# A change to a kernel

A Trainium2 kernel in Tile. Each change is traced through the code before it is run; then its result is given, and at the end why.

## The inputs

From the reference program:

~~~python
D_MODEL = 1024
BATCH = 1
SEQ = 512
DEPTH = 1
D_MIX = D_MODEL
D_CONV = D_MIX // 2
D_ATTN = D_MIX - D_CONV
HEAD_DIM = 64
N_HEADS = D_ATTN // HEAD_DIM
CONV_KERNEL = 31
DILATED_BRANCHES = ((128, 1), (512, 4), (2048, 16))
ROPE_THETA = 10000.0
N_EXPERTS = 32
TOP_K = 4
D_FF = D_MODEL
SWIGLU_LIMIT = 7.0
SWIGLU_ALPHA = 1.702
EXPERT_BLOCK = 128
LN_EPS = 1e-5
DEEPNORM_ALPHA = float((2 * DEPTH) ** 0.25)
DEEPNORM_BETA = float((8 * DEPTH) ** -0.25)
D_IN_PROJ = 2 * D_CONV + 3 * D_ATTN
kernel_name = "hymba_conformer_dilated_moe_deepnorm"
_drawn_inputs = setup_inputs
def setup_inputs(seed: int = 0) -> dict:
    key = jax.random.key(seed)
    ks = jax.random.split(key, 24)
    def nrm(k, shape, scale):
        return jax.random.normal(k, shape, jnp.float32) * scale
    L = DEPTH
    w_in = nrm(ks[2], (L, D_MODEL, D_IN_PROJ), D_MODEL ** -0.5)
    v_scale = jnp.concatenate([jnp.ones((D_IN_PROJ - D_ATTN,), jnp.float32),
                               jnp.full((D_ATTN,), DEEPNORM_BETA, jnp.float32)])
    w_in = w_in * v_scale
    positions = jnp.broadcast_to(jnp.arange(SEQ, dtype=jnp.int32), (BATCH, SEQ))
    return {
        "x": nrm(ks[0], (BATCH, SEQ, D_MODEL), 1.0),
        "positions": positions,
        "w_in": w_in,
        "conv_w": nrm(ks[3], (L, CONV_KERNEL, D_CONV), CONV_KERNEL ** -0.5),
        "conv_b": nrm(ks[4], (L, D_CONV), 0.02),
        "conv_ln_g": 1.0 + nrm(ks[5], (L, D_CONV), 0.02),
        "conv_ln_b": nrm(ks[6], (L, D_CONV), 0.02),
        "conv_pw_w": nrm(ks[7], (L, D_CONV, D_CONV), D_CONV ** -0.5 * DEEPNORM_BETA),
        "conv_pw_b": nrm(ks[8], (L, D_CONV), 0.02),
        "w_out": nrm(ks[9], (L, D_MIX, D_MODEL), D_MIX ** -0.5 * DEEPNORM_BETA),
        "ln1_g": 1.0 + nrm(ks[10], (L, D_MODEL), 0.02),
        "ln1_b": nrm(ks[11], (L, D_MODEL), 0.02),
        "router_w": nrm(ks[12], (L, D_MODEL, N_EXPERTS), D_MODEL ** -0.5),
        "router_b": nrm(ks[13], (L, N_EXPERTS), 0.01),
        "exp_w_gate": nrm(ks[14], (L, N_EXPERTS, D_MODEL, D_FF), D_MODEL ** -0.5),
        "exp_b_gate": nrm(ks[15], (L, N_EXPERTS, D_FF), 0.02),
        "exp_w_up": nrm(ks[16], (L, N_EXPERTS, D_MODEL, D_FF), D_MODEL ** -0.5),
        "exp_b_up": nrm(ks[17], (L, N_EXPERTS, D_FF), 0.02),
        "exp_w_down": nrm(ks[18], (L, N_EXPERTS, D_FF, D_MODEL), D_FF ** -0.5 * DEEPNORM_BETA),
        "exp_b_down": nrm(ks[19], (L, N_EXPERTS, D_MODEL), 0.02),
        "ln2_g": 1.0 + nrm(ks[20], (L, D_MODEL), 0.02),
        "ln2_b": nrm(ks[21], (L, D_MODEL), 0.02),
    }
def setup_inputs(seed=0):
    import zlib
    import numpy as np
    out = dict(_drawn_inputs(seed))
    spreads = {}
    factors = {'conv_b': 6.098,
     'conv_ln_g': 4.778,
     'conv_ln_b': 8.0,
     'conv_pw_b': 4.698,
     'router_b': 2.929,
     'exp_b_gate': 8.0,
     'exp_b_up': 8.0,
     'exp_b_down': 6.497,
     'ln2_g': 2.95,
     'ln2_b': 2.748}
    for name, (base, spread) in spreads.items():
        noise = np.random.default_rng([zlib.crc32(name.encode()), seed]).standard_normal(out[name].shape)
        drawn = base * np.exp(spread * noise) if base else spread * noise
        out[name] = __import__('jax').numpy.asarray(drawn.astype(out[name].dtype))
    for name, factor in factors.items():
        out[name] = (out[name] * factor).astype(out[name].dtype)
    return out
~~~

## The kernel

This version passes the check below. Parts that the changes do not touch are left out, as marked.

~~~python
import math
from contextlib import ExitStack
import concourse.bass as bass
import concourse.tile as tile
from concourse import mybir
from concourse.bass import ds
from concourse._compat import with_exitstack
F32 = mybir.dt.float32
F32R = mybir.dt.float32r
BF = mybir.dt.bfloat16
I32 = mybir.dt.int32
U32 = mybir.dt.uint32
AF = mybir.ActivationFunctionType
OP = mybir.AluOpType
AX = mybir.AxisListType
T, D, H, E, NE, TOPK = 512, 1024, 8, 64, 32, 4
TT, KT = T // 128, D // 128
DC = 512
KW = 31
EPS = 1e-5
ALPHA = float(2.0 ** 0.25)
# ... lines 22 to 24 left out
def plan():
    by = {n: [p for p in range(1, NE) if NBLK[p] == n] for n in (4, 3, 2, 1)}
    units = {4: [[p] for p in by[4]], 6: [by[3][i:i + 2] for i in range(0, len(by[3]), 2)], 2: [[p] for p in by[2]]}
    seq, work = [0], 4
    while any(units.values()):
        mean = sum(NBLK) / NE
        pick = min((n for n in units if units[n]),
                   key=lambda n: abs(work + n - mean * (len(seq) + len(units[n][0]))))
        seq += units[pick].pop(0)
        work += pick
    seq += by[1]
    rows, n = [], 0
    for p in seq:
# ... lines 38 to 44 stand in the diff
    c = np.zeros((128, CN), np.float32)
    p = np.arange(128)
# ... lines 47 to 54 stand in the diff
    c[:, C_QOFF] = p // 32 - 4
    c[:, C_P1] = p + 1
    c[:, C_EID] = p % 32
    c[:, C_KEYC] = 31 - p % 32 + BIG * (p % 32 == 0)
    c[:, C_KEYR:C_KEYR + 32] = 31 - np.arange(32) + BIG * (np.arange(32) == 0)
    c[:, C_HI:C_HI + 4] = 128 * np.arange(4)
    c[:, C_CAP:C_CAP + 32] = 32 * np.array(NBLK)
    return c
@with_exitstack
def tile_layer(ctx: ExitStack, tc: tile.TileContext, x, positions, w_in, conv_w, conv_b, conv_ln_g,
               conv_ln_b, conv_pw_w, conv_pw_b, w_out, ln1_g, ln1_b, router_w, router_b, exp_w_gate,
               exp_b_gate, exp_w_up, exp_b_up, exp_w_down, exp_b_down, ln2_g, ln2_b, cst_d, out,
               stop=None, dbg=None):
# ... lines 68 to 74 stand in the diff
    ctx.enter_context(tc.manual_schedule())
    stream, got = [], {}
    def win(name, c0):
        def f():
            t = wpool.tile([128, KT, 512], F32, name="wt")
            SP.dma_start(t, w_in[0, :, c0:c0 + 512].rearrange("(k p) f -> p k f", p=128))
            got[name] = t
        return f
    def wpw():
        t = wpool.tile([128, 4, 512], F32, name="wt")
        SP.dma_start(t, conv_pw_w[0].rearrange("(k p) f -> p k f", p=128))
        got["pw"] = t
    def wout(i):
        def f():
            t = wpool.tile([128, 4, 1024], F32, name="wt")
# ... lines 90 to 96 stand in the diff
    size = {"a": NW, "b": NWB}
    def advance(ring=None):
        if ring:
            freed[ring] += 1
        while nxt[0] < len(stream):
            r, f = stream[nxt[0]]
            if made[r] - freed[r] >= size[r]:
                break
            f()
            made[r] += 1
            nxt[0] += 1
    cst = per.tile([128, CN], F32, name="cst")
    S.dma_start(cst, cst_d)
    acc = per.tile([128, TT, D], F32, name="acc")
    for tt in range(TT):
        SP.dma_start(acc[:, tt], x[0, tt * 128:(tt + 1) * 128, :])
    advance()
# ... lines 114 to 125 stand in the diff
    fw = fr.enter_context(tc.tile_pool(name="fwork", bufs=2))
    pg = fr.enter_context(tc.tile_pool(name="pg", bufs=3, space=PSUM))
# ... lines 128 to 152 stand in the diff
    for cpart in (6.28125, 0.0019350051879882812, 3.0199159819540e-07):
# ... lines 154 to 333 stand in the diff
            V.tensor_tensor(cv[:, c], cv[:, c], rs, OP.mult)
            S.activation(u[:, c, 0:T], cv[:, c], AF.Silu, bias=cT[:, c, KW + 2:KW + 3], scale=cT[:, c, KW + 1:KW + 2])
            yield
        for o in range(4):
            ps = pg.tile([128, T], F32, name="pgt")
            for k in range(4):
# ... lines 340 to 347 stand in the diff
        st = fw.tile([128, 16], F32, name="lst")
# ... lines 349 to 356 stand in the diff
            V.scalar_tensor_tensor(z[:, c], acc[:, tt, c], ALPHA, ps, op0=OP.mult, op1=OP.add)
            V.bn_stats(st[:, hf * 6:hf * 6 + 6], z[:, c])
        V.bn_aggr(st[:, 12:14], st[:, 0:12])
        S.activation(st[:, 14:15], st[:, 13:14], AF.Sqrt, bias=epsc)
        V.reciprocal(st[:, 14:15], st[:, 14:15])
        V.scalar_tensor_tensor(z, z, st[:, 12:13], g1, op0=OP.subtract, op1=OP.mult)
        zv = z.rearrange("p (b q c) -> p q b c", b=8, q=4)
        bv = b1.rearrange("p (b q c) -> p q b c", b=8, q=4)
        for q in range(4):
            V.scalar_tensor_tensor(acc[:, tt, q * 256:(q + 1) * 256].rearrange("p (b c) -> p b c", b=8),
# ... lines 367 to 397 stand in the diff
                m = hf * 4 + j
                P.transpose(pt[:, j], acc[:, tt, m * 128:(m + 1) * 128], ident)
            if hf:
                S.activation(rT[:, 4:8], pt, AF.Copy)
            else:
                V.tensor_copy(rT[:, 0:4], pt)
        ps = pS.tile([128, 512], F32, name="ps")
        for m in range(8):
            P.matmul(ps[:, 0:NE], rT[:, m], rw[:, m], start=(m == 0), stop=(m == 7))
        L = fw.tile([128, NE], F32, name="L")
        V.tensor_tensor(L, ps[:, 0:NE], rb, OP.add)
        v8 = fw.tile([128, 8], F32, name="v8")
        V.max(v8, L)
        i8 = fw.tile([128, 8], U32, name="i8")
        V.max_index(i8, v8, L)
        sm = fw.tile([128, 16], F32, name="sm")
        V.tensor_scalar(sm[:, 0:1], v8[:, 0:1], -1.0, None, op0=OP.mult)
        S.activation(sm[:, 4:8], v8[:, 0:4], AF.Exp, bias=sm[:, 0:1], accum_out=sm[:, 1:2])
        V.tensor_copy(sm[:, 8:12], i8[:, 0:4])
# ... lines 417 to 437 stand in the diff
    for tt in range(TT):
        for _ in outp(tt):
            pass
        if tt:
            router(tt - 1)
    advance("a")
    advance("a")
    if stop == "front":
        SP.dma_start(dbg["x1"].rearrange("(t p) d -> p t d", p=128), acc)
        fr.close()
        return
    router(TT - 1)
    pc = pg.tile([128, 64], F32, name="pgt")
    for tt in range(TT):
        P.matmul(pc[:, 0:NE], onesb, MG[:, tt, 0], start=(tt == 0), stop=(tt == TT - 1))
    for tt in range(TT):
        P.matmul(pc[:, NE:NE + 1], mrep[:, tt].rearrange("p a e -> p (a e)"), onesb[:, 0:1], start=(tt == 0),
                 stop=(tt == TT - 1))
    key = fp.tile([128, 3 * NE], F32, name="key")
    V.scalar_tensor_tensor(key[:, 0:NE], pc[:, 0:NE], 32.0, cst[:, C_KEYR:C_KEYR + NE], op0=OP.mult, op1=OP.add)
    V.scalar_tensor_tensor(key[:, 64:65], pc[:, NE:NE + 1], 32.0, cst[:, C_KEYC:C_KEYC + 1], op0=OP.mult, op1=OP.add)
    V.tensor_scalar(key[:, NE:2 * NE], key[:, 0:NE], key[:, 64:65], 0.0, op0=OP.is_gt, op1=OP.add,
# ... lines 460 to 466 stand in the diff
    eidb = fp.tile([128, 1], BF, name="eidb")
    V.tensor_copy(eidb, cst[:, C_EID:C_EID + 1])
    pe = pS.tile([128, 512], F32, name="ps")
    P.matmul(pe[0:1, 0:NE], eidb[0:NE], perm[0:NE], start=True, stop=True)
    eidf = per.tile([1, NE], F32, name="eidf")
    V.tensor_copy(eidf, pe[0:1, 0:NE])
    eidi = per.tile([1, NE], I32, name="eidi")
    V.tensor_copy(eidi, eidf)
    pp = pg.tile([128, TT, 4, NE], F32, name="pgt")
# ... lines 476 to 482 stand in the diff
    for tt in range(TT):
        P.matmul(pr[:, tt], tri, mp[:, tt], start=True, stop=(tt == 0))
# ... lines 485 to 525 stand in the diff
    mw = mo.enter_context(tc.tile_pool(name="mw", bufs=2))
    gd = mo.enter_context(tc.tile_pool(name="gd", bufs=4, space=PSUM))
    cb = mo.enter_context(tc.tile_pool(name="cb", bufs=3, space=PSUM))
    sl = mo.enter_context(tc.tile_pool(name="sl", bufs=1, space=PSUM))
    iota1 = cst[:, C_IOTA1:C_IOTA1 + T]
    i1b = mw.tile([128, 128], BF, name="i1b", bufs=1)
    V.tensor_copy(i1b, cst[:, C_IOTA1:C_IOTA1 + 128])
    def expert_loads(tag, e):
        def gu_piece(c):
            def f():
                ei = e()
                t = wpool.tile([128, 2, 2, D], F32, name="wt")
                for gu, src in enumerate((exp_w_gate, exp_w_up)):
                    SP.dma_start(t[:, :, gu], src[0, ei, c * 256:(c + 1) * 256, :].rearrange(
                        "e (k p) f -> p (e k) f", p=128))
                got[tag, "gu", c] = t
            return f
        def dn_piece(c):
            def f():
                ei = e()
                t = wpb.tile([128, 4, D], F32, name="wb")
                SP.dma_start(t, exp_w_down[0, ei, c * 512:(c + 1) * 512, :].rearrange(
                    "e (k p) f -> p (e k) f", p=128))
                got[tag, "dn", c] = t
            return f
        return [("a", gu_piece(c)) for c in range(4)] + [("b", dn_piece(c)) for c in range(2)]
    def slots(g, members, rank, auxp):
        oh = mw.tile([128, TT, 128], BF, name="oh")
# ... lines 554 to 560 left out
        ps = sl.tile([128, 32], F32, name="sl")
        for tt in range(TT):
            P.matmul(ps[:, 0:2], oh[:, tt], auxp(members[0][0], tt)[:, 0:2], start=(tt == 0), stop=(tt == TT - 1))
        for p, r0, nr, b0 in members:
            for r in range(r0, r0 + nr):
                for tt in range(TT):
                    for q in range(4):
                        P.matmul(ps[q * 32:(q + 1) * 32, 4 + 5 * r:9 + 5 * r], oh[:, tt, r * 32:(r + 1) * 32], auxp(p, tt),
                                 start=(tt == 0), stop=(tt == TT - 1))
        ss = mw.tile([128, 32], F32, name="ss")
# ... lines 571 to 573 left out
        tk = mw.tile([128, 16], F32, name="tk", bufs=4)
        V.tensor_tensor(tk[:, 0:1], ss[:, 0:1], ss[:, 1:2], OP.add)
        V.tensor_tensor(tk[:, 4:4 + used], sv[:, :, 0], sv[:, :, 1], OP.add)
# ... lines 577 to 585 left out
    def xpose(st):
        st["xT"] = mw.tile([128, 4, 8, 32], F32, name="xTg")
        n = st["used"]
        V.transpose(st["xT"][:, 0:n].rearrange("p r b t -> p (r b t)"), st["xg"][:, 0:n].rearrange("p r c -> p (r c)"))
    def swiglu(st, r, ps):
# ... lines 591 to 594 left out
        sg = mw.tile([128, 256], F32, name="sg")
        V.tensor_scalar(gm, ps[:, 0], LIMIT, None, op0=OP.min)
        S.activation(sg, gm, AF.Sigmoid, scale=SALPHA)
        V.tensor_scalar(um, ps[:, 1], LIMIT, -LIMIT, op0=OP.min, op1=OP.max)
        V.scalar_tensor_tensor(um, um, 1.0, gm, op0=OP.add, op1=OP.mult)
        V.scalar_tensor_tensor(um, um, st["tk"][:, 8 + r:9 + r], sg, op0=OP.mult, op1=OP.mult)
        V.transpose(st["hT"][:, r].rearrange("p b t -> p (b t)"), um)
    def expert(tag, rows, sel, fill):
        ps = [gd.tile([128, 2, 256], F32, name="gd") for _ in rows]
# ... lines 604 to 618 left out
        units, i = [], 0
# ... lines 620 to 641 left out
        for u_, (st, r, n) in enumerate(units):
# ... lines 643 to 648 left out
            else:
                for q in range(4):
                    S.activation(y[r * 32:r * 32 + 32, q * 256:(q + 1) * 256], d[q * 32:q * 32 + 32, 0:256], AF.Copy)
    def combine(st):
        y, n = st["y"], st["used"]
        cg = mw.tile([128, T], F32R, name="cg", bufs=1)
        V.tensor_scalar(cg, iota1, st["tk"][:, 0:1], None, op0=OP.is_equal)
        if n < 4:
            V.memset(y[n * 32:128], 0.0)
        yh = mw.tile([128, D], F32R, name="yh", bufs=1)
        yl = mw.tile([128, D], F32R, name="yl", bufs=1)
        V.tensor_copy(yh, y)
        V.tensor_tensor(yl, y, yh.bitcast(F32), OP.subtract)
        for tt in range(TT):
            for hf in range(2):
                c = slice(hf * 512, (hf + 1) * 512)
                ps = cb.tile([128, 512], F32, name="cb")
                P.matmul(ps, cg[:, tt * 128:(tt + 1) * 128], yh[:, c], start=True, stop=False)
                P.matmul(ps, cg[:, tt * 128:(tt + 1) * 128], yl[:, c], start=False, stop=True)
                V.tensor_tensor(acc[:, tt, c], acc[:, tt, c], ps, OP.add)
            yield
    order, ngrp = plan()
    members = [[] for _ in range(ngrp)]
    for p, rows in order:
        for b, (g, r) in enumerate(rows):
# ... lines 674 to 676 left out
            else:
                members[g].append((p, r, 1, b))
    def place_expert(p):
        reg = []
        def f():
            if not reg:
                reg.append(SP.value_load(eidi[0:1, p:p + 1], min_val=0, max_val=NE - 1) if p else 0)
            return ds(reg[0], 1)
        return f
    for p, rows in order:
        stream += expert_loads(p, place_expert(p))
    advance()
    GS, combs = {}, []
    def need(g):
        if g < ngrp and g not in GS:
            GS[g] = slots(g, members[g], lambda p, tt: rk1[:, tt, p:p + 1], lambda p, tt: aux[:, tt, p])
    def fill():
        while combs:
            if next(combs[0], 0) is None:
                return
            combs.pop(0)
    def last_group(i):
# ... lines 699 to 704 stand in the diff
        for g in range(last_group(i + 1) + 1):
            need(g)
        expert(p, [(GS[g], r) for g, r in rows], selr[:, p], fill)
        for g in range(last_group(i + 1) + 1):
            if "xT" not in GS[g]:
                xpose(GS[g])
        while done < ngrp and (i + 1 == NE or order[i + 1][1][0][0] > done):
            combs.append(combine(GS[done]))
            done += 1
    n_it = nc.values_load(nit[0:1, 0:1], min_val=0, max_val=64)
    while combs:
        fill()
    ctr = mw.tile([128, 1], F32, name="ctr", bufs=1)
    V.memset(ctr, 0.0)
    with tc.For_i(0, n_it, 1):
        se = mw.tile([128, 4, NE], F32, name="se", bufs=1)
        V.tensor_scalar(se[:, 0], ov[:, 1], ctr, None, op0=OP.is_le)
        V.scalar_tensor_tensor(se[:, 0], ov[:, 2], ctr, se[:, 0], op0=OP.is_gt, op1=OP.mult)
        V.tensor_scalar(se[:, 1], ov[:, 1], ctr, -128.0, op0=OP.subtract, op1=OP.mult)
        V.tensor_tensor(se[:, 1], se[:, 1], cap, OP.add)
        V.tensor_tensor(se[:, 1], se[:, 1], se[:, 0], OP.mult)
        lr = mw.tile([128, 16], F32, name="lr", bufs=1)
        V.tensor_reduce(lr[:, 0:1], se[:, 1], axis=AX.X, op=OP.add)
        t3 = mw.tile([128, 5, NE], F32, name="t3", bufs=1)
        ax = mw.tile([128, TT, 5], BF, name="ax", bufs=1)
        axf = mw.tile([128, TT, 5], F32, name="axf", bufs=1)
        for tt in range(TT):
            V.tensor_tensor(t3[:, 0], rk1[:, tt], se[:, 0], OP.mult)
            V.tensor_reduce(lr[:, 4 + tt:5 + tt], t3[:, 0], axis=AX.X, op=OP.add)
        V.tensor_scalar(lr[:, 4:8], lr[:, 4:8], lr[:, 0:1], None, op0=OP.subtract)
        for tt in range(TT):
            V.tensor_tensor(t3, aux[:, tt].rearrange("p e j -> p j e"), se[:, 0:1].to_broadcast([128, 5, NE]), OP.mult)
            V.tensor_reduce(axf[:, tt], t3, axis=AX.X, op=OP.add)
        V.tensor_copy(ax, axf)
        V.tensor_tensor(se[:, 2], perm, se[:, 0], OP.mult)
        V.tensor_reduce(lr[:, 1:2], se[:, 2], axis=AX.X, op=OP.add)
        sel = mw.tile([128, 32], BF, name="sel", bufs=1)
        V.tensor_copy(sel, lr[:, 1:2].to_broadcast([128, 32]))
        V.tensor_tensor(se[0:1, 3], eidf, se[0:1, 0], OP.mult)
        V.tensor_reduce(lr[0:1, 2:3], se[0:1, 3], axis=AX.X, op=OP.add)
        ei = mw.tile([1, 1], I32, name="ei", bufs=1)
        V.tensor_copy(ei, lr[0:1, 2:3])
        V.tensor_scalar(ctr, ctr, 1.0, None, op0=OP.add)
        reg = SP.value_load(ei[0:1, 0:1], min_val=0, max_val=NE - 1)
        st = slots(0, [(0, 0, 4, 0)], lambda p, tt: lr[:, 4 + tt:5 + tt], lambda p, tt: ax[:, tt])
# ... lines 750 to 752 left out
        stream[:] = expert_loads("loop", lambda: ds(reg, 1))
# ... lines 754 to 756 left out
        for _ in combine(st):
# ... lines 758 to 766 left out
    for tt in range(TT):
        st = mw.tile([128, 16], F32, name="lst")
        for hf in range(2):
# ... lines 770 to 784 left out
def kernel(**inputs):
# ... lines 786 to 790 left out
    def give(name, a):
        arrays[f"in_{name}_dram"] = a
        args.append(nc.dram_tensor(f"in_{name}_dram", a.shape, mybir.dt.from_np(a.dtype), kind="ExternalInput").ap())
# ... lines 794 to 796 left out
    args.append(nc.dram_tensor("out_0_dram", (1, T, D), F32, kind="ExternalOutput").ap())
# ... lines 798 to 801 left out
~~~

## The check

Each version is built for the chip and then run in the instruction-level simulator with its race detector on. The run must end, and the outputs must be finite and agree with the reference within bounds. A version can fail by a data race, a semaphore race, a deadlock, NaN or inf, wrong values, a read of memory that it has not written, or a refusal by the build. The simulator fills memory that was never written with NaN and refuses most reads of bytes that still belong to an earlier tile. Tile gives a tile its slot at its first write; tiles of one tag take their slots in the order in which the code first writes them, while other ready work may be reordered; a deadlock over slots is found when the kernel is built. The race detector takes semaphore waits and drains, with what follows from them, as order. Queue order serves between TensorE's matmuls and transposes, except in the row-tile case below; on another engine it does not order a compute instruction's write after an earlier compute instruction's read, whatever the distance. It also counts as data races, when nothing orders them, two engines on one PSUM bank and 32-partition quadrant, reads included; two matmuls from different row tiles of one tiling mode into one bank and quadrant; and two Pool instructions in which different Q7 cores both read or both write the same 16 partitions, the cores being counted from each operand's start partition. A wait on an engine's compute instruction covers its earlier compute instructions. Most reads of SBUF or PSUM bytes last written under another tensor's name are refused, padding included.

## Change 1, to the kernel above

~~~diff
--- before.py
+++ after.py
@@ -38,7 +38,7 @@
         rows.append((p, [((n + b) // 4, (n + b) % 4) for b in range(NBLK[p])]))
         n += NBLK[p]
     return rows, -(-n // 4)
-C_ID, C_MASK, C_INVF, C_TRI, C_IOTA1, C_IOTA32 = 0, 128, 640, 672, 800, 1312
+C_ID, C_MASK, C_INVF, C_SGN, C_TRI, C_IOTA1, C_IOTA32 = 0, 128, 640, 641, 672, 800, 1312
 C_QOFF, C_P1, C_EID, C_KEYC, C_KEYR, C_HI, C_CAP, CN = 1344, 1345, 1346, 1347, 1348, 1380, 1384, 1416
 def shape_constants():
     import numpy as np
@@ -47,8 +47,9 @@
     c[:, C_ID:C_ID + 128] = np.eye(128)
     dlt = p[:, None] + 384 - np.arange(512)[None, :]
     mult = ((dlt <= 128) * 1 + (dlt % 4 == 0) * 1 + (dlt % 16 == 0) * 1) * (dlt >= 0)
-    c[:, C_MASK:C_MASK + 512] = np.where(mult > 0, np.log(np.maximum(mult, 1)), -1e30)
-    c[:, C_INVF:C_INVF + 32] = 10000.0 ** (-np.arange(0, 64, 2, dtype=np.float64) / 64)
+    c[:, C_MASK:C_MASK + 512] = 8.0 * np.where(mult > 0, np.log(np.maximum(mult, 1)), -1e29)
+    c[:, C_INVF] = 10000.0 ** (-2.0 * (p % 32) / 64)
+    c[:, C_SGN] = np.where(p % 64 < 32, -1.0, 1.0)
     c[:, C_TRI:C_TRI + 128] = p[:, None] < p[None, :]
     c[:, C_IOTA1:C_IOTA1 + 512] = np.arange(1, 513)
     c[:, C_IOTA32:C_IOTA32 + 32] = np.arange(32)
@@ -68,7 +69,7 @@
     nc = tc.nc
     V, S, P, G, SP = nc.vector, nc.scalar, nc.tensor, nc.gpsimd, nc.sync
     PSUM = bass.MemoryType.PSUM
-    NW, NWB = 5, 2
+    NW, NWB = 4, 3
     per = ctx.enter_context(tc.tile_pool(name="per", bufs=1))
     wpool = ctx.enter_context(tc.tile_pool(name="wts", bufs=NW))
     dram = ctx.enter_context(tc.tile_pool(name="scr", bufs=1, space=bass.MemoryType.DRAM))
@@ -90,7 +91,7 @@
             SP.dma_start(t, w_out[0, i * 512:(i + 1) * 512, :].rearrange("(k p) f -> p k f", p=128))
             got["wo", i] = t
         return f
-    stream += [("a", f) for f in (win("gt", 512), win("a", 0), win("q", 1024), win("k", 1536),
+    stream += [("a", f) for f in (win("gt", 512), win("a", 0), win("k", 1536), win("q", 1024),
                                   win("v", 2048), wpw, wout(0), wout(1))]
     nxt = [0]
     made, freed = {"a": 0, "b": 0}, {"a": 0, "b": 0}
@@ -114,12 +115,6 @@
     def bc(ap, n):
         return bass.AP(tensor=ap.tensor, offset=ap.offset, ap=[[0, 128], [1, n]])
     ident = cst[:, C_ID:C_ID + 128]
-    identb = per.tile([128, 128], BF, name="identb")
-    V.tensor_copy(identb, ident)
-    tri = per.tile([128, 128], BF, name="tri")
-    V.tensor_copy(tri, cst[:, C_TRI:C_TRI + 128])
-    onesb = per.tile([128, 128], BF, name="onesb")
-    V.memset(onesb, 1.0)
     x1d = dram.tile([T * 4, 256], F32, name="x1d")
     fr = ExitStack()
     fp = fr.enter_context(tc.tile_pool(name="front", bufs=1))
@@ -128,25 +123,54 @@
     pS = fr.enter_context(tc.tile_pool(name="pS", bufs=2, space=PSUM))
     pT = fr.enter_context(tc.tile_pool(name="pT", bufs=2, space=PSUM))
     pO = fr.enter_context(tc.tile_pool(name="pO", bufs=1, space=PSUM))
-    cw = fp.tile([36, DC], F32, name="cw")
+    cw = fw.tile([36, DC], F32, name="sg")
     S.dma_start(cw[0:KW], conv_w[0])
     for i, v in enumerate((conv_b, conv_ln_g, conv_ln_b, conv_pw_b)):
         S.dma_start(cw[KW + i:KW + i + 1], v)
-    posi = fp.tile([128, TT], I32, name="posi")
-    S.dma_start(posi, positions[0].rearrange("(t p) -> p t", p=128))
+    posi = fw.tile([128, T], I32, name="psb")
+    S.dma_start(posi, bc(positions, T))
     rw = fp.tile([128, 8, NE], F32, name="rw")
     rsrc = router_w[0].rearrange("(h l q c) e -> l q c h e", h=2, l=4, q=4, c=32)
-    for l in range(4):
-        for q in range(4):
-            S.dma_start(rw[l * 32:(l + 1) * 32, 2 * q:2 * q + 2, :], rsrc[l, q])
     rb = fp.tile([128, NE], F32, name="rb")
-    S.dma_start(rb, bc(router_b, NE))
-    posf = fp.tile([128, TT], F32, name="posf")
-    V.tensor_copy(posf, posi)
-    rt = fw.tile([128, 4, TT, 32], F32, name="t1", bufs=1)
-    ang, kk, sn, cs = (rt[:, i] for i in range(4))
-    V.tensor_tensor(ang, cst[:, None, C_INVF:C_INVF + 32].to_broadcast([128, TT, 32]),
-                    posf[:, :, None].to_broadcast([128, TT, 32]), OP.mult)
+    xh = fw.tile([128, KT, T], F32R, name="xh", bufs=1)
+    xl = fw.tile([128, KT, T], F32R, name="xl", bufs=1)
+    def split(hi, lo, src):
+        S.activation(hi, src, AF.Copy)
+        V.tensor_tensor(lo, src, hi.bitcast(F32), OP.subtract)
+    for tt in range(TT):
+        for hf in range(2):
+            ps = pg.tile([128, 4, 128], F32, name="pgt")
+            for j in range(4):
+                k = hf * 4 + j
+                P.transpose(ps[:, j], acc[:, tt, k * 128:(k + 1) * 128], ident)
+            ix = (slice(None), slice(hf * 4, hf * 4 + 4), slice(tt * 128, (tt + 1) * 128))
+            split(xh[ix], xl[ix], ps)
+    units = [(n, c) for c in range(4) for n in ("gt", "a")] + [(n, c) for c in range(4) for n in ("k", "q", "v")]
+    WS = {}
+    def split_w(i):
+        if i < len(units):
+            n, c = units[i]
+            wh = fw.tile([128, KT, 128], F32R, name="wh")
+            wl = fw.tile([128, KT, 128], F32R, name="wl")
+            split(wh, wl, got[n][:, :, c * 128:(c + 1) * 128])
+            WS[i] = (wh, wl)
+            if c == 3:
+                advance("a")
+    def unit_mm(i):
+        wh, wl = WS.pop(i)
+        ps = pg.tile([128, T], F32, name="pgt")
+        for pas, (w, xx) in enumerate(((wh, xh), (wh, xl), (wl, xh))):
+            for k in range(KT):
+                P.matmul(ps, w[:, k], xx[:, k], start=(pas == 0 and k == 0), stop=(pas == 2 and k == KT - 1))
+            if pas < 2:
+                yield None
+        yield ps
+    split_w(0)
+    split_w(1)
+    ang = fp.tile([128, T], F32, name="cosT")
+    kk = fp.tile([128, T], F32, name="sinT")
+    V.tensor_copy(kk, posi)
+    V.tensor_scalar(ang, kk, cst[:, C_INVF:C_INVF + 1], None, op0=OP.mult)
     MAGIC = 12582912.0
     V.tensor_scalar(kk, ang, 1.0 / (2 * math.pi), MAGIC, op0=OP.mult, op1=OP.add)
     V.tensor_scalar(kk, kk, MAGIC, None, op0=OP.subtract)
@@ -154,180 +178,169 @@
         V.scalar_tensor_tensor(ang, kk, -cpart, ang, op0=OP.mult, op1=OP.add)
     PI_DN = 3.1415925
     V.tensor_scalar(ang, ang, PI_DN, -PI_DN, op0=OP.min, op1=OP.max)
-    V.scalar_tensor_tensor(kk, ang, -1.0, ang, op0=OP.mult, op1=OP.max)
-    hpi = fp.tile([128, 1], F32, name="hpi")
-    V.memset(hpi, math.pi / 2)
-    S.activation(sn, ang, AF.Sin)
-    S.activation(cs, kk, AF.Sin, bias=hpi, scale=-1.0)
-    rot = {}
-    for nm, sc in (("q", 0.125), ("k", 1.0)):
-        co = fp.tile([128, TT, E], F32, name="co" + nm)
-        si = fp.tile([128, TT, E], F32, name="si" + nm)
-        for hf in range(2):
-            V.tensor_scalar(co[:, :, hf * 32:(hf + 1) * 32], cs, sc, None, op0=OP.mult)
-            V.tensor_scalar(si[:, :, hf * 32:(hf + 1) * 32], sn, sc if hf else -sc, None, op0=OP.mult)
-        rot[nm] = (co, si)
+    hpi = fp.tile([128, 2], F32, name="hpi")
+    V.memset(hpi[:, 0:1], math.pi / 2)
+    V.memset(hpi[:, 1:2], EPS)
+    epsc = hpi[:, 1:2]
+    sinT, cosT = kk, ang
+    S.activation(sinT, ang, AF.Sin)
+    V.scalar_tensor_tensor(cosT, ang, -1.0, ang, op0=OP.mult, op1=OP.max)
+    S.activation(cosT, cosT, AF.Sin, bias=hpi[:, 0:1], scale=-1.0)
+    V.tensor_scalar(sinT, sinT, cst[:, C_SGN:C_SGN + 1], None, op0=OP.mult)
     cT = fp.tile([128, 4, 36], F32, name="cT")
     ps = pT.tile([128, 512], F32, name="pt")
     for c in range(4):
         P.transpose(ps[:, c * 36:c * 36 + 35], cw[0:35, c * 128:(c + 1) * 128], ident[0:35, 0:35])
-    S.activation(cT[:, :, 0:35], ps[:, 0:144].rearrange("p (c k) -> p c k", c=4)[:, :, 0:35], AF.Copy)
-    xT = fp.tile([128, KT, T], F32, name="xT")
-    for tt in range(TT):
-        for hf in range(2):
-            ps = pg.tile([128, 4, 128], F32, name="pgt")
-            for j in range(4):
-                k = hf * 4 + j
-                P.transpose(ps[:, j], acc[:, tt, k * 128:(k + 1) * 128], ident)
-            dst = xT[:, hf * 4:hf * 4 + 4, tt * 128:(tt + 1) * 128]
-            if hf:
-                S.activation(dst, ps, AF.Copy)
-            else:
-                V.tensor_copy(dst, ps)
+    V.tensor_copy(cT[:, :, 0:35], ps[:, 0:144].rearrange("p (c k) -> p c k", c=4)[:, :, 0:35])
     PADW = KW - 1
     u = fp.tile([128, 4, PADW + T], F32, name="u")
     V.memset(u[:, :, 0:PADW], 0.0)
     cv = fp.tile([128, 4, T], F32, name="cv")
     convq = []
-    def conv_op(c, j):
-        if j == 0:
-            V.tensor_scalar(cv[:, c], u[:, c, 0:T], cT[:, c, 0:1], cT[:, c, KW:KW + 1], op0=OP.mult,
-                            op1=OP.add)
+    def conv(n):
+        for c, j in convq[:n]:
+            if j == 0:
+                V.tensor_scalar(cv[:, c], u[:, c, 0:T], cT[:, c, 0:1], cT[:, c, KW:KW + 1], op0=OP.mult, op1=OP.add)
+            else:
+                V.scalar_tensor_tensor(cv[:, c], u[:, c, j:j + T], cT[:, c, j:j + 1], cv[:, c], op0=OP.mult, op1=OP.add)
+        del convq[:n]
+    identb = per.tile([128, 128], BF, name="identb")
+    tri = per.tile([128, 128], BF, name="tri")
+    onesb = per.tile([128, 128], BF, name="onesb")
+    ones_c = fp.tile([128, 128], F32, name="ones_c")
+    kz = [fp.tile([128, 2, T], F32, name=f"kz{i}") for i in range(2)]
+    for z in kz:
+        G.memset(z[64:128, 0], 0.0)
+        G.memset(z[0:64, 1], 0.0)
+    G.memset(onesb, 1.0)
+    G.memset(ones_c, 1.0 / DC)
+    vt = fp.tile([128, TT, DC], F32, name="vt")
+    attT = fp.tile([128, 4, T], F32, name="attT")
+    PR, QK = {}, {}
+    def post(i, ps):
+        n, c = units[i]
+        if n == "gt":
+            PR["sg"] = fw.tile([128, T], F32, name="sg")
+            S.activation(PR["sg"], ps, AF.Sigmoid)
+        elif n == "a":
+            V.tensor_tensor(u[:, c, PADW:PADW + T], ps, PR["sg"], OP.mult)
+            convq.extend((c, j) for j in range(KW))
+        elif n == "v":
+            vT = fw.tile([128, T], F32, name="sg")
+            S.activation(vT, ps, AF.Copy)
+            QK["v", c] = vT
         else:
-            V.scalar_tensor_tensor(cv[:, c], u[:, c, j:j + T], cT[:, c, j:j + 1], cv[:, c], op0=OP.mult,
-                                   op1=OP.add)
-    def conv(n):
-        for _ in range(min(n, len(convq))):
-            conv_op(*convq.pop(0))
-    for c in range(4):
-        pgt = pg.tile([128, T], F32, name="pgt")
-        for k in range(KT):
-            P.matmul(pgt, got["gt"][:, k, c * 128:(c + 1) * 128], xT[:, k], start=(k == 0), stop=(k == KT - 1))
-        sg = fw.tile([128, T], F32, name="sg")
-        S.activation(sg, pgt, AF.Sigmoid)
-        pa = pg.tile([128, T], F32, name="pgt")
-        for k in range(KT):
-            P.matmul(pa, got["a"][:, k, c * 128:(c + 1) * 128], xT[:, k], start=(k == 0), stop=(k == KT - 1))
-        V.tensor_tensor(u[:, c, PADW:PADW + T], pa, sg, OP.mult)
-        convq += [(c, j) for j in range(KW)]
-        conv(22)
-    advance("a")
-    advance("a")
-    qT = fp.tile([128, 4, T], F32, name="qT")
-    kTt = fp.tile([128, 4, T], F32, name="kTt")
-    vt = fp.tile([128, TT, DC], F32, name="vt")
-    def proj(tt):
-        tok = slice(tt * 128, (tt + 1) * 128)
-        for nm, dst in (("q", qT), ("k", kTt), ("v", None)):
-            ps = pg.tile([128, 512], F32, name="pgt")
-            for k in range(KT):
-                P.matmul(ps, xT[:, k, tok], got[nm][:, k], start=(k == 0), stop=(k == KT - 1))
-                if k == KT // 2 - 1:
-                    yield
-            if nm == "v":
-                S.activation(vt[:, tt], ps, AF.Copy)
-                yield
-                return
-            co, si = rot[nm]
-            t1 = fw.tile([128, H, E], F32, name="t1", bufs=1)
-            t2 = fw.tile([128, H, E], F32, name="t2", bufs=1)
-            pv = ps.rearrange("p (h e) -> p h e", h=H)
-            V.tensor_tensor(t1, pv, co[:, tt:tt + 1, :].to_broadcast([128, H, E]), OP.mult)
-            V.tensor_tensor(t2[:, :, 0:32], pv[:, :, 32:64],
-                            si[:, tt:tt + 1, 0:32].to_broadcast([128, H, 32]), OP.mult)
-            V.tensor_tensor(t2[:, :, 32:64], pv[:, :, 0:32],
-                            si[:, tt:tt + 1, 32:64].to_broadcast([128, H, 32]), OP.mult)
-            V.tensor_tensor(t1, t1, t2, OP.add)
-            yield
-            pt = pT.tile([128, 4, 128], F32, name="pt")
-            for j in range(4):
-                P.transpose(pt[:, j], t1[:, 2 * j:2 * j + 2, :].rearrange("p h e -> p (h e)"), ident)
-            S.activation(dst[:, :, tok], pt, AF.Copy)
-            yield
-    def att(tt):
-        n = (tt + 1) * 128
-        tok = slice(tt * 128, n)
-        mask = cst[:, C_MASK + (3 - tt) * 128:C_MASK + 512]
-        po = pO.tile([128, 4, 128], F32, name="po")
+            sw = fw.tile([128, T], F32, name="sg")
+            for q in range(4):
+                S.activation(sw[q * 32:(q + 1) * 32], ps[(q ^ 1) * 32:(q ^ 1) * 32 + 32], AF.Copy)
+            t1 = fw.tile([128, T], F32, name="qr" if n == "q" else "psb")
+            V.tensor_tensor(t1, ps, cosT, OP.mult)
+            V.tensor_tensor(sw, sw, sinT, OP.mult)
+            if n == "q":
+                V.tensor_tensor(t1, t1, sw, OP.add)
+                QK["q", c] = t1
+            else:
+                for h in range(2):
+                    r = slice(h * 64, h * 64 + 64)
+                    V.tensor_tensor(kz[c % 2][r, h], t1[r], sw[r], OP.add)
+    def v_tok(c):
+        vT = QK.pop(("v", c))
+        pt = pT.tile([128, 4, 128], F32, name="pt")
+        for j in range(4):
+            P.transpose(pt[:, j], vT[:, j * 128:(j + 1) * 128], ident)
+        S.activation(vt[:, :, c * 128:(c + 1) * 128], pt, AF.Copy)
+    def att(c):
+        v_tok(c)
+        qr, kc = QK["q", c], kz[c % 2]
+        po = pO.tile([128, T], F32, name="po")
         PP = {}
-        def score(h):
-            r = slice((h % 2) * 64, (h % 2) * 64 + 64)
-            ps = pS.tile([128, 512], F32, name="ps")
-            P.matmul(ps[:, 0:n], qT[r, h // 2, tok], kTt[r, h // 2, 0:n], start=True, stop=True)
-            s = fw.tile([128, 512], F32, name="s")
-            st = fw.tile([128, 4], F32, name="st", bufs=4)
-            V.tensor_tensor_reduce(out=s[:, 0:n], in0=ps[:, 0:n], in1=mask, scale=1.0, scalar=-3e38,
-                                   op0=OP.add, op1=OP.max, accum_out=st[:, 0:1])
-            V.tensor_scalar(st[:, 1:2], st[:, 0:1], -1.0, None, op0=OP.mult)
-            S.activation(s[:, 0:n], s[:, 0:n], AF.Exp, bias=st[:, 1:2], accum_out=st[:, 2:3])
-            PP[h] = (s, st)
-        def trans(h):
-            s, st = PP[h]
-            V.reciprocal(st[:, 3:4], st[:, 2:3])
-            V.tensor_scalar(s[:, 0:n], s[:, 0:n], st[:, 3:4], None, op0=OP.mult)
-            pt = pT.tile([128, 4, 128], F32, name="pt")
+        def score(tt):
+            n = (tt + 1) * 128
+            mask = cst[:, C_MASK + (3 - tt) * 128:C_MASK + 512]
+            for h in range(2):
+                ps = pS.tile([128, T], F32, name="ps")
+                P.matmul(ps[:, 0:n], qr[:, tt * 128:n], kc[:, h, 0:n], start=True, stop=True)
+                s = fw.tile([128, T], F32, name="s", bufs=4)
+                st = fw.tile([128, 4], F32, name="st", bufs=8)
+                V.tensor_tensor_reduce(out=s[:, 0:n], in0=ps[:, 0:n], in1=mask, scale=0.125, scalar=-3e38, op0=OP.add,
+                                       op1=OP.max, accum_out=st[:, 0:1])
+                V.tensor_scalar(st[:, 1:2], st[:, 0:1], -1.0, None, op0=OP.mult)
+                S.activation(s[:, 0:n], s[:, 0:n], AF.Exp, bias=st[:, 1:2], accum_out=st[:, 2:3])
+                PP[tt, h] = (s, st)
+        def trans(tt):
+            n = (tt + 1) * 128
+            for h in range(2):
+                s, st = PP[tt, h]
+                V.reciprocal(st[:, 3:4], st[:, 2:3])
+                V.tensor_scalar(s[:, 0:n], s[:, 0:n], st[:, 3:4], None, op0=OP.mult)
+                pt = pT.tile([128, 4, 128], F32, name="pt")
+                for j in range(tt + 1):
+                    P.transpose(pt[:, j], s[:, j * 128:(j + 1) * 128], ident)
+                pb = fw.tile([128, 4, 128], F32, name="psb")
+                S.activation(pb[:, 0:tt + 1], pt[:, 0:tt + 1], AF.Copy)
+                PP[tt, h] = pb
+        def pv(tt):
+            pb = [PP.pop((tt, h)) for h in range(2)]
             for j in range(tt + 1):
-                P.transpose(pt[:, j], s[:, j * 128:(j + 1) * 128], ident)
-            pT_sb = fw.tile([128, 4, 128], F32, name="psb")
-            S.activation(pT_sb[:, 0:tt + 1], pt[:, 0:tt + 1], AF.Copy)
-            PP[h] = pT_sb
-        def pv(h):
-            pb = PP.pop(h)
-            r = slice((h % 2) * 64, (h % 2) * 64 + 64)
-            for j in range(tt + 1):
-                P.matmul(po[r, h // 2], vt[:, j, h * E:(h + 1) * E], pb[:, j], start=(j == 0), stop=(j == tt))
+                for h in range(2):
+                    P.matmul(po[h * 64:h * 64 + 64, tt * 128:(tt + 1) * 128],
+                             vt[:, j, c * 128 + h * 64:c * 128 + h * 64 + 64], pb[h][:, j], start=(j == 0), stop=(j == tt))
         score(0)
         yield
-        for h in range(H):
-            if h + 1 < H:
-                score(h + 1)
+        for tt in range(TT):
+            if tt + 1 < TT:
+                score(tt + 1)
             yield
-            trans(h)
+            trans(tt)
             yield
-            pv(h)
-        S.activation(attT[:, :, tok], po, AF.Copy)
+            pv(tt)
+        V.tensor_copy(attT[:, c], po)
         yield
-    def drive(main, fill, ratio=1.0, cv_n=0):
-        m, f = list_steps(main), list_steps(fill)
+    def chain(lo, hi, cvn):
+        for i in range(lo, hi):
+            for ps in unit_mm(i):
+                if ps is not None:
+                    split_w(i + 2)
+                    post(i, ps)
+                conv(cvn)
+                yield
+    def drive(main, fill, ratio=1.0):
         credit = 0.0
-        for _ in m:
-            conv(cv_n)
+        fill = iter(fill)
+        for _ in main:
             credit += ratio
             while credit >= 1.0:
                 credit -= 1.0
-                next(f, None)
-        for _ in f:
-            conv(cv_n)
-    def list_steps(g):
-        return iter(g) if g is not None else iter(())
-    attT = fp.tile([128, 4, T], F32, name="attT")
-    drive(proj(0), None, cv_n=3)
-    drive(att(0), proj(1), ratio=0.6, cv_n=1)
-    drive(att(1), proj(2), ratio=0.6, cv_n=2)
-    drive(att(2), proj(3), ratio=0.6, cv_n=2)
-    conv(1000)
-    for _ in range(3):
-        advance("a")
-    ones_c = fp.tile([128, 128], F32, name="ones_c")
-    V.memset(ones_c, 1.0 / DC)
-    epsc = fp.tile([128, 1], F32, name="epsc")
-    V.memset(epsc, EPS)
+                next(fill, None)
+        for _ in fill:
+            pass
+    for _ in chain(0, 8, 4):
+        pass
+    V.tensor_copy(identb, ident)
+    V.tensor_copy(tri, cst[:, C_TRI:C_TRI + 128])
+    for l in range(4):
+        for q in range(4):
+            S.dma_start(rw[l * 32:(l + 1) * 32, 2 * q:2 * q + 2, :], rsrc[l, q])
+    S.dma_start(rb, bc(router_b, NE))
+    for _ in chain(8, 11, 3):
+        pass
+    for c in range(3):
+        drive(chain(11 + 3 * c, 14 + 3 * c, 2), att(c))
     def convtail():
+        conv(1000)
         pm = pg.tile([128, T], F32, name="pgt")
         for c in range(4):
             P.matmul(pm, ones_c, cv[:, c], start=(c == 0), stop=(c == 3))
         yield
-        sq = []
         for c in range(4):
             V.tensor_tensor(cv[:, c], cv[:, c], pm, OP.subtract)
             q2 = fw.tile([128, T], F32, name="sg")
             S.activation(q2, cv[:, c], AF.Square)
-            sq.append(q2)
             if c == 0:
                 pvv = pg.tile([128, T], F32, name="pgt")
             P.matmul(pvv, ones_c, q2, start=(c == 0), stop=(c == 3))
             yield
-        rs = fw.tile([128, T], F32, name="t1", bufs=1)
+        rs = fw.tile([128, T], F32, name="qr")
         S.activation(rs, pvv, AF.Sqrt, bias=epsc)
         V.reciprocal(rs, rs)
         for c in range(4):
@@ -340,8 +353,8 @@
                 P.matmul(ps, got["pw"][:, k, o * 128:(o + 1) * 128], u[:, k, 0:T], start=(k == 0), stop=(k == 3))
             S.activation(cv[:, o], ps, AF.Identity, bias=cT[:, o, KW + 3:KW + 4])
             yield
-        advance()
-    zs = xT.rearrange("p k t -> p (k t)").rearrange("p (a d) -> p a d", a=TT)
+        advance("a")
+    zs = None
     def outp(tt):
         tok = slice(tt * 128, (tt + 1) * 128)
         z = zs[:, tt]
@@ -349,8 +362,8 @@
         for hf in range(2):
             ps = pg.tile([128, 512], F32, name="pgt")
             for k in range(KT):
-                P.matmul(ps, (cv[:, k, tok] if k < 4 else attT[:, k - 4, tok]), got["wo", k // 4][:, k % 4, hf * 512:(hf + 1) * 512],
-                         start=(k == 0), stop=(k == KT - 1))
+                P.matmul(ps, (cv[:, k, tok] if k < 4 else attT[:, k - 4, tok]),
+                         got["wo", k // 4][:, k % 4, hf * 512:(hf + 1) * 512], start=(k == 0), stop=(k == KT - 1))
                 if k % 4 == 3:
                     yield
             c = slice(hf * 512, (hf + 1) * 512)
@@ -367,31 +380,22 @@
                                    zv[:, q], st[:, 14:15], bv[:, q], op0=OP.mult, op1=OP.add)
         SP.dma_start(x1d[tt * 512:(tt + 1) * 512, :].rearrange("(p q) c -> p (q c)", q=4), acc[:, tt])
         yield
-    def seq(*gs):
-        for g in gs:
-            yield from g
-    drive(att(3), convtail(), ratio=0.8)
-    kf = kTt.rearrange("p k t -> p (k t)")
-    g1, b1 = kf[:, 0:D], kf[:, D:2 * D]
+    drive(att(3), convtail(), ratio=1.3)
+    zs = fw.tile([128, TT, D], F32, name="xh", bufs=1)
+    bfs = fw.tile([128, 4, TT * 4 * NE], BF, name="xl", bufs=1)
+    g1, b1 = (z.rearrange("p k t -> p (k t)") for z in kz)
     S.dma_start(g1, bc(ln1_g, D))
     S.dma_start(b1, bc(ln1_b, D))
-    rTs = qT.rearrange("p k t -> p (k t)").rearrange("p (a m t) -> p a m t", a=2, m=8)
-    vf = vt.rearrange("p k t -> p (k t)")
-    bdn, t0 = vf[:, 0:D], vf[:, D:2 * D]
-    V.memset(bdn, 0.0)
-    S.dma_start(bdn[0:NE], exp_b_down[0])
     rk1 = per.tile([128, TT, NE], F32, name="rk1")
     aux = per.tile([128, TT, NE, 5], BF, name="aux")
     V.tensor_copy(aux[:, :, :, 0], cst[:, C_HI:C_HI + 4][:, :, None].to_broadcast([128, TT, NE]))
     V.tensor_copy(aux[:, :, :, 1], cst[:, C_P1:C_P1 + 1][:, :, None].to_broadcast([128, TT, NE]))
-    MG = fp.tile([128, TT, 4, NE], BF, name="MG")
-    mrep = fp.tile([128, TT, 4, NE], BF, name="mrep")
-    MGT = fp.tile([128, TT, 128], BF, name="MGT")
-    GT = u[:, 0, 0:T]
-    V.memset(GT, 0.0)
+    MG, mrep = (bfs[:, i].rearrange("p (t a e) -> p t a e", t=TT, a=4) for i in range(2))
+    MGT = bfs[:, 2].rearrange("p (t c) -> p t c", t=TT)
+    Gf = per.tile([128, TT, NE], F32, name="Gf")
     def router(tt):
         tok = slice(tt * 128, (tt + 1) * 128)
-        rT = rTs[:, tt % 2]
+        rT = fw.tile([128, 8, 128], F32, name="wh")
         for hf in range(2):
             pt = pT.tile([128, 4, 128], F32, name="pt")
             for j in range(4):
@@ -417,21 +421,18 @@
         ohk = fw.tile([128, 4, NE], F32, name="ohk")
         V.tensor_tensor(ohk, cst[:, None, C_IOTA32:C_IOTA32 + NE].to_broadcast([128, 4, NE]),
                         sm[:, 8:12][:, :, None].to_broadcast([128, 4, NE]), OP.is_equal)
-        msk = fw.tile([128, 3, NE], F32, name="msk")
+        msk = fw.tile([128, 2, NE], F32, name="msk")
         V.tensor_reduce(msk[:, 0], ohk.rearrange("p k e -> p e k"), axis=AX.X, op=OP.add)
         V.tensor_copy(MG[:, tt, 0], msk[:, 0])
         V.tensor_copy(mrep[:, tt], msk[:, 0:1].to_broadcast([128, 4, NE]))
         V.reciprocal(sm[:, 2:3], sm[:, 1:2])
         V.tensor_scalar(sm[:, 4:8], sm[:, 4:8], sm[:, 2:3], None, op0=OP.mult)
         V.tensor_tensor(ohk, ohk, sm[:, 4:8][:, :, None].to_broadcast([128, 4, NE]), OP.mult)
-        V.tensor_reduce(msk[:, 1], ohk.rearrange("p k e -> p e k"), axis=AX.X, op=OP.add)
-        V.tensor_copy(MG[:, tt, 1], msk[:, 1])
-        V.tensor_tensor(msk[:, 2], msk[:, 1], MG[:, tt, 1], OP.subtract)
-        V.tensor_copy(MG[:, tt, 2], msk[:, 2])
-        V.tensor_tensor(MG[:, tt, 3], msk[:, 2], MG[:, tt, 2], OP.subtract)
-        pt = pT.tile([128, 128], F32, name="pt")
-        P.transpose(pt[0:NE, 0:128], msk[:, 1], ident)
-        S.activation(GT[0:NE, tok], pt[0:NE], AF.Copy)
+        V.tensor_reduce(Gf[:, tt], ohk.rearrange("p k e -> p e k"), axis=AX.X, op=OP.add)
+        V.tensor_copy(MG[:, tt, 1], Gf[:, tt])
+        V.tensor_tensor(msk[:, 1], Gf[:, tt], MG[:, tt, 1], OP.subtract)
+        V.tensor_copy(MG[:, tt, 2], msk[:, 1])
+        V.tensor_tensor(MG[:, tt, 3], msk[:, 1], MG[:, tt, 2], OP.subtract)
         ptb = pT.tile([128, 128], BF, name="pt")
         P.transpose(ptb, MG[:, tt].rearrange("p a e -> p (a e)"), identb)
         V.tensor_copy(MGT[:, tt], ptb)
@@ -460,7 +461,7 @@
                     accum_out=key[:, 65:66])
     perm = per.tile([128, NE], BF, name="perm")
     V.tensor_scalar(perm, cst[:, C_IOTA32:C_IOTA32 + NE], key[:, 65:66], None, op0=OP.is_equal)
-    bd = fp.tile([128, 4, NE], BF, name="bd")
+    bd = bfs[:, 3, 0:128].rearrange("p (a e) -> p a e", a=4)
     V.memset(bd, 0.0)
     for j in range(4):
         V.tensor_copy(bd[j * 32:(j + 1) * 32, j], perm[j * 32:(j + 1) * 32])
@@ -476,7 +477,7 @@
     for tt in range(TT):
         P.matmul(pp[:, tt].rearrange("p a e -> p (a e)"), MGT[:, tt], bd.rearrange("p a e -> p (a e)"), start=True,
                  stop=True)
-    mp = fp.tile([128, TT, NE], BF, name="mp")
+    mp = per.tile([128, TT, NE], BF, name="mp")
     V.tensor_copy(mp, pp[:, :, 0])
     V.tensor_copy(aux[:, :, :, 2:5].rearrange("p t e j -> p t j e"), pp[:, :, 1:4])
     pr = pg.tile([128, TT, NE], F32, name="pgt")
@@ -485,41 +486,6 @@
         for i in range(tt):
             P.matmul(pr[:, tt], onesb, mp[:, i], start=False, stop=(i == tt - 1))
     V.scalar_tensor_tensor(rk1, pr, 1.0, mp, op0=OP.add, op1=OP.mult)
-    selr = per.tile([128, NE, 32], BF, name="selr")
-    V.tensor_copy(selr, perm[:, :, None].to_broadcast([128, NE, 32]))
-    ov = per.tile([128, 4, NE], F32, name="ov")
-    pcs = pS.tile([128, 512], F32, name="ps")
-    for tt in range(TT):
-        P.matmul(pcs[:, 0:NE], onesb, mp[:, tt], start=(tt == 0), stop=(tt == TT - 1))
-    cap = cst[:, C_CAP:C_CAP + NE]
-    V.tensor_tensor(ov[:, 0], pcs[:, 0:NE], cap, OP.subtract)
-    V.tensor_scalar(ov[:, 1], ov[:, 0], 0.0, None, op0=OP.is_gt)
-    for r in range(1, 4):
-        V.scalar_tensor_tensor(ov[:, 1], ov[:, 0], 128.0 * r, ov[:, 1], op0=OP.is_gt, op1=OP.add)
-    V.tensor_copy(ov[:, 2], ov[:, 1])
-    for sft in (1, 2, 4, 8, 16):
-        V.tensor_copy(ov[:, 3], ov[:, 2])
-        V.tensor_tensor(ov[:, 2, sft:NE], ov[:, 3, sft:NE], ov[:, 3, 0:NE - sft], OP.add)
-    V.tensor_tensor(ov[:, 1], ov[:, 2], ov[:, 1], OP.subtract)
-    nit = per.tile([1, 1], I32, name="nit")
-    V.tensor_copy(nit, ov[0:1, 2, NE - 1:NE])
-    bdp = bdn.rearrange("p (b q c) -> p q b c", b=8, q=4)
-    for tt in range(TT):
-        for hf in range(2):
-            ps = pg.tile([128, 512], F32, name="pgt")
-            P.matmul(ps, GT[:, tt * 128:(tt + 1) * 128], bdp[:, 2 * hf:2 * hf + 2], start=True, stop=True)
-            c = slice(hf * 512, (hf + 1) * 512)
-            V.scalar_tensor_tensor(acc[:, tt, c], acc[:, tt, c], ALPHA, ps, op0=OP.mult, op1=OP.add)
-    bT = per.tile([96, 2, D], BF, name="bT")
-    for gu, src in enumerate((exp_b_gate, exp_b_up)):
-        for j in range(3):
-            S.dma_start(t0[j * 32:(j + 1) * 32], src[0])
-        V.tensor_copy(bT[:, gu], t0[0:96])
-        V.tensor_tensor(t0[0:96], t0[0:96], bT[:, gu], OP.subtract)
-        for j in (1, 2):
-            V.tensor_copy(bT[j * 32:(j + 1) * 32, gu], t0[j * 32:(j + 1) * 32])
-        V.tensor_tensor(t0[64:96], t0[64:96], bT[64:96, gu], OP.subtract)
-        V.tensor_copy(bT[64:96, gu], t0[64:96])
     fr.close()
     mo = ExitStack()
     wpb = mo.enter_context(tc.tile_pool(name="wtsb", bufs=NWB))
@@ -699,6 +665,52 @@
         return order[min(i, NE - 1)][1][-1][0]
     for g in range(last_group(0) + 1):
         need(g)
+    selr = mw.tile([128, NE, 32], BF, name="selr", bufs=1)
+    V.tensor_copy(selr, perm[:, :, None].to_broadcast([128, NE, 32]))
+    bT = mw.tile([96, 2, D], BF, name="bT", bufs=1)
+    for gu, src in enumerate((exp_b_gate, exp_b_up)):
+        t0 = mw.tile([128, D], F32, name="yh", bufs=1)
+        for j in range(3):
+            S.dma_start(t0[j * 32:(j + 1) * 32], src[0])
+        V.tensor_copy(bT[:, gu], t0[0:96])
+        V.tensor_tensor(t0[0:96], t0[0:96], bT[:, gu], OP.subtract)
+        for j in (1, 2):
+            V.tensor_copy(bT[j * 32:(j + 1) * 32, gu], t0[j * 32:(j + 1) * 32])
+        V.tensor_tensor(t0[64:96], t0[64:96], bT[64:96, gu], OP.subtract)
+        V.tensor_copy(bT[64:96, gu], t0[64:96])
+    bdn = mw.tile([128, D], F32, name="yl", bufs=1)
+    V.memset(bdn, 0.0)
+    S.dma_start(bdn[0:NE], exp_b_down[0])
+    GT = mw.tile([128, T], F32, name="cg", bufs=1)
+    V.memset(GT, 0.0)
+    ps = cb.tile([128, 512], F32, name="cb")
+    for tt in range(TT):
+        P.transpose(ps[0:NE, tt * 128:(tt + 1) * 128], Gf[:, tt], ident)
+    V.tensor_copy(GT[0:NE], ps[0:NE])
+    bdp = bdn.rearrange("p (b q c) -> p q b c", b=8, q=4)
+    for tt in range(TT):
+        for hf in range(2):
+            ps = cb.tile([128, 512], F32, name="cb")
+            P.matmul(ps, GT[:, tt * 128:(tt + 1) * 128], bdp[:, 2 * hf:2 * hf + 2], start=True, stop=True)
+            c = slice(hf * 512, (hf + 1) * 512)
+            V.scalar_tensor_tensor(acc[:, tt, c], acc[:, tt, c], ALPHA, ps, op0=OP.mult, op1=OP.add)
+    ov = mw.tile([128, 4, NE], F32, name="ov", bufs=1)
+    pcs = cb.tile([128, 512], F32, name="cb")
+    for tt in range(TT):
+        P.matmul(pcs[:, 0:NE], onesb, mp[:, tt], start=(tt == 0), stop=(tt == TT - 1))
+    cap = cst[:, C_CAP:C_CAP + NE]
+    V.tensor_tensor(ov[:, 0], pcs[:, 0:NE], cap, OP.subtract)
+    V.tensor_scalar(ov[:, 1], ov[:, 0], 0.0, None, op0=OP.is_gt)
+    for r in range(1, 4):
+        V.scalar_tensor_tensor(ov[:, 1], ov[:, 0], 128.0 * r, ov[:, 1], op0=OP.is_gt, op1=OP.add)
+    V.tensor_copy(ov[:, 2], ov[:, 1])
+    for sft in (1, 2, 4, 8, 16):
+        V.tensor_copy(ov[:, 3], ov[:, 2])
+        V.tensor_tensor(ov[:, 2, sft:NE], ov[:, 3, sft:NE], ov[:, 3, 0:NE - sft], OP.add)
+    V.tensor_tensor(ov[:, 1], ov[:, 2], ov[:, 1], OP.subtract)
+    nit = mw.tile([1, 1], I32, name="nit", bufs=1)
+    V.tensor_copy(nit, ov[0:1, 2, NE - 1:NE])
+    for g in range(last_group(0) + 1):
         xpose(GS[g])
     done = 0
     for i, (p, rows) in enumerate(order):
~~~

### Trace

1. Hunks in order.
- Constants: `C_SGN` at column 641; `C_INVF` becomes one column; the mask is multiplied by 8.
- `NW, NWB = 4, 3`; the load stream puts `k` before `q`.
- `identb`, `tri` and `onesb` move later. `cw` takes tag `sg`, `posi` takes `psb`, and `xh`/`xl`/`wh`/`wl` become F32R pairs.
- Projections become 20 `units`, with RoPE in transposed layout. `kz` is two zero-padded key tiles, filled by `G.memset`.
- Attention runs per head pair `c` and is driven beside `chain`.
- `zs` and `bfs` reuse tags `xh` and `xl`; `g1`, `b1` reuse `kz`; `Gf` and `mp` go to `per`.
- `selr`, `bT`, `bdn`, `GT`, `ov` and `nit` move into the expert phase, partly on tags `yh`, `yl`, `cg` and `cb`.

2. Constants and RoPE. Rows 0..31 of a head need x1·cos − x2·sin. `ps[(q ^ 1) * 32 ...]` fetches the partner 32 rows away, and `C_SGN` is −1 where `p % 64 < 32`. Column 641 lies below `C_TRI` = 672. cos is sin(π/2 − |ang|), and the in-place `cosT` write follows the `S.activation(sinT, ang, ...)` read through the tracked dependency. The mask carries 8·log and the sum is scaled by 0.125, which agrees if the scale covers the sum; the Trainium skill does not say.

3. Weight ring. Does a four-slot ring starve `v`? The first `advance()` makes gt, a, k, q. `split_w(6)` has n=gt, c=3, so it frees gt and loads v. `split_w(7)` loads pw. `split_w(10)` is the first read of `got["v"]`, and it comes later. Units 17, 18 and 19 free k, q, v and load wo0, wo1. `convtail` frees pw and two later `advance("a")` free wo0 and wo1: 8 made, 8 freed.

4. Front space, in bytes.
- `wts`: 65536.
- `per`: 5664+16384+768+512+1280+512+64+256+256 = 25696.
- `fp`: rw 1024, rb 128, cos/sin 4096, hpi 32, cT 576, u 8672, cv 8192, ones_c 512, kz 8192, vt 8192, attT 8192, key 384, eidb 32 = 48224.
- `fw`: sg 4096, psb 4096, xh+xl 32768, wh+wl 16384, qr 4096, s 8192, small tiles 2432 = 72064.
The sum is 211520 against about 208 KiB (224 KiB less the 16 KiB scratch that the Trainium skill's SBUF page gives). It fits by about 1,300. In the expert phase the rings still hold seven 16 KiB tiles, and only `Gf` and `mp` add 768.

5. Tag `psb`, two slots. Could k's `t1` ask for a slot while two `pb` tiles await `pv`? In `drive(chain(11,14), att(0))`, main steps 1 and 2 are followed by `score(0)` and `score(1)`. Main step 3 runs `post` for k, and only then does fill step 3 run `trans(0)`. Later `psb` users are only `trans` pairs, each popped by `pv` before the next. Drives 14..16 and 17..19 repeat this, so no circular wait arises.

6. Tags `sg`, `qr` and `s`. `vT` from unit 10 is read by `v_tok` at fill step 1, before unit 11 allocates `sw` at main step 3. `qr` holds q0, q1, then q2 after att(0); `rs` comes after att(2) has finished with q2. `s` has at most two row blocks × 2 heads = 4 live, equal to its `bufs=4`.

7. PSUM. Banks are 3+2+2+1 = 8 in front and 4+3+1 = 8 later. In `po`, head 0 writes partitions 0..63 and head 1 writes 64..127, so the interleaved groups lie in different quadrants. The `start` at tt=1 clears bits only, while tt=0 is complete. All contractions there use K=128, so no pair of row tiles meets. The ACT and DVE reads of a unit's `ps` share a bank, and tile tracking serializes such pairs.

8. `kz` contents. Even c uses tile 0, odd c tile 1. k1 writes `kz[1]` while att(0) reads `kz[0]`, and k2 writes `kz[0]` only after att(0) has been emitted. The zero halves, rows 64..127 of h=0 and 0..63 of h=1, are never overwritten before `g1`/`b1`. Values are sound.

9. The new Pool instructions. The order is `G.memset(z[64:128, 0], 0.0)`, `G.memset(z[0:64, 1], 0.0)` for two tiles, then `G.memset(onesb, 1.0)` and `G.memset(ones_c, 1.0 / DC)`. Do different Q7 cores write the same 16 partitions?
Counting cores from the operand's start, `z[64:128, 0]` has core 0 on 64..79, core 1 on 80..95, core 2 on 96..111 and core 3 on 112..127. `onesb` starts at partition 0, so core 4 writes 64..79, core 5 writes 80..95, and so on to core 7. Cores 0..3 and 4..7 therefore both write partitions 64..127.
The `z[0:64, 1]` memsets use cores 0..3 on 0..63, as `onesb` does there, and do not add a clash.

10. Is there a wait between them? The tiles are distinct, so there is no read-after-write or overlapping write from which a dependency follows. All are first writes in fresh `fp`/`per` slots, so no release wait stands in between. No Pool drain is printed. The Trainium skill's GPSIMD page says that consecutive Pool instructions are not a barrier between Q7 cores; a wait on completion is needed. The check counts such a pair as a race even where the bytes differ. Nothing printed closes this one.

11. Step 10 treats the rule as covering partitions and not bytes, as the check words it. If the detector required common bytes, these disjoint tiles would be clean. That is the remaining doubt.

12. Reused tiles. `zs` and `bfs` are first written after unit 19's matmuls have been emitted. MG, mrep, MGT and `bd` are written under `bfs` before their reads. `hpi` supplies `epsc` before `convtail`. Router `rT` uses `wh`, 4096 bytes, the same size.

13. Expert phase. `GT` is zeroed over 128 rows, then 0..31 are copied; `bdn` is likewise zeroed before its DMA. `t0` is read only at 0..95, all loaded. `selr` and `bT` precede the first `expert`, and the ALPHA scaling of `acc` precedes every `combine`. F32R tiles are written in that dtype before the matmuls.

14. Weighing. Slots, space, accumulation groups and values close on the printed lines. The open item is the partial-partition memset of `kz` against the full memsets of `onesb` and `ones_c`, unordered on every schedule and early in the program. The forecast is a data race between Pool instructions.

Verdict before the run: it fails with a data race (chance of passing: 36 in 100).

### Result

The version passed the check.

## Why change 1 passed

A near version deadlocked:

~~~text
DeadlockException: Deadlock detected!
Tile wt_1057 (needed by I-1058, InstDMACopy from kernel.py::91) is waiting for a slot of tag 'wt' (without tag= or offset=, a tile's tag is its name) of pool 'wts' (bufs=4); all of that tag's slots are held by wt_370, wt_415, wt_76, wt_78.
Tile ps_740 (needed by I-741, InstMatmult from kernel.py::262) is waiting for a slot of tag 'ps' (without tag= or offset=, a tile's tag is its name) of pool 'pS' (bufs=2); all of that tag's slots are held by ps_716, ps_723.
[cut]
~~~

From that version to this one:

~~~diff
--- before.py
+++ after.py
@@ -299,7 +299,7 @@
     def chain(lo, hi, cvn):
         for i in range(lo, hi):
-            split_w(i + 2)
             for ps in unit_mm(i):
                 if ps is not None:
+                    split_w(i + 2)
                     post(i, ps)
                 conv(cvn)
~~~

The riskiest place is the two-slot `wh`/`wl` ring while attention is interleaved. `split_w(i + 2)` needs the slots of unit `i`, and `wl` is read last in pass `pas == 2` of `unit_mm(i)`. In this version `split_w(i + 2)` stands under `if ps is not None:`, so all passes of unit `i` are already ahead of it in code order and no later `score` matmul can block them.

The near version called it before `unit_mm(i)`. Its split therefore waited on vector for matmuls that `drive` interleaves with `att`. By the code, the likely first case is unit 11. `score(0)` fills both `ps` slots. Their `V.tensor_tensor_reduce` is queued behind the split's `V.tensor_tensor(lo, ...)`. `score(1)` needs a `ps` slot on TensorE, ahead of the third pass of unit 11, which alone frees `wl`. The message fits: `ps_740` waits while `ps_716` and `ps_723` hold `pS`. The `wt_1057` DMA is likely a follower, since `wt` slots are freed by the blocked splits. The printed lines of the message name neither `wh` nor `wl`. The rule comes from the code and the message: a slot's release must not sit behind its waiter in queue order.

The trace in hindsight. Step 10 and the forecast that step 14 builds on it went wrong. Step 9's core count from the start partition is right: cores 0 to 3 for `z[64:128, 0]` and cores 4 to 7 for `onesb` write partitions 64 to 127. But step 10 took distinct tiles to mean no wait, from the lack of a printed one. Tile generates the semaphores, so that absence proves nothing. The pass shows that the detector found the pair ordered or did not count it. Likely a wait is added; no printed line shows which, and the pass does not show that the chip is safe. Step 11's doubt about common bytes does not follow the check's wording, which names partitions.

Steps 5 and 6 visited `psb`, `sg`, `qr` and `s`, but no step tested `wh`, `wl` or `pS` across `chain` and `att`. The place of `split_w(i + 2)` after the last pass was printed and is what keeps the slots free. The byte sums in step 4 recount correctly to 211520.

To carry over. When two generators interleave on the same in-order queues, check for each multi-buffered tag that the readers which free its old slot are issued before the write that needs it, and that nothing interleaved between them waits on work behind that write.
